# A change to a kernel

A Trainium2 kernel in raw Bass for eight cores. Each change is traced through the code before it is run; then its result is given, and at the end why.

## The inputs

From the reference program:

~~~python
D_MODEL = 2048
BATCH = 4
SEQ = 2048
DEPTH = 1
DEC_BATCH = 8
DEC_SEQ = 8
PAST_LEN = 16384
PAGE_SIZE = 128
N_HEADS_A = 8
HEAD_DIM = 128
D_ATTN = N_HEADS_A * HEAD_DIM
D_CONV = D_MODEL - D_ATTN
CONV_WIDTH = 31
DILATED_PATTERNS = ((128, 1), (512, 4), (2048, 16))
MAX_WINDOW = max(w for w, _ in DILATED_PATTERNS)
BAND_BLOCK = 128
D_FF = 4 * D_MODEL
D_IN = 3 * D_ATTN + 2 * D_CONV
LN_EPS = 1e-5
DN_ALPHA = (2 * DEPTH) ** 0.25
DN_BETA = (8 * DEPTH) ** -0.25
ATTN_SCALE = HEAD_DIM ** -0.5
kernel_name = 'hymba_dilated_attn_conformer_conv_decode_step'
def setup_inputs(seed: int = 0) -> dict:
    key = jax.random.key(seed)
    ks = jax.random.split(key, 18)
    n_buf = min(MAX_WINDOW, PAST_LEN)
    nrm = lambda k, shape, scale: jax.random.normal(k, shape, jnp.float32) * scale
    return {
        'x_prompt': nrm(ks[0], (BATCH, SEQ, D_MODEL), 1.0),
        'x_sample': nrm(ks[1], (DEC_BATCH, DEC_SEQ, D_MODEL), 1.0),
        'cache_k': nrm(ks[2], (DEPTH, DEC_BATCH, n_buf, N_HEADS_A, HEAD_DIM), 1.0),
        'cache_v': nrm(ks[3], (DEPTH, DEC_BATCH, n_buf, N_HEADS_A, HEAD_DIM), 1.0),
        'state_conv': nrm(ks[4], (DEPTH, DEC_BATCH, CONV_WIDTH - 1, D_CONV), 0.5),
        'w_in': nrm(ks[5], (DEPTH, D_MODEL, D_IN), D_MODEL ** -0.5),
        'w_dw': nrm(ks[6], (DEPTH, CONV_WIDTH, D_CONV), CONV_WIDTH ** -0.5),
        'b_dw': nrm(ks[7], (DEPTH, D_CONV), 0.02),
        'ln_conv_g': 1.0 + nrm(ks[8], (DEPTH, D_CONV), 0.02),
        'ln_conv_b': nrm(ks[9], (DEPTH, D_CONV), 0.02),
        'w_out': nrm(ks[10], (DEPTH, D_ATTN + D_CONV, D_MODEL), (D_ATTN + D_CONV) ** -0.5 * DN_BETA),
        'ln1_g': 1.0 + nrm(ks[11], (DEPTH, D_MODEL), 0.02),
        'ln1_b': nrm(ks[12], (DEPTH, D_MODEL), 0.02),
        'w_up': nrm(ks[13], (DEPTH, D_MODEL, D_FF), D_MODEL ** -0.5),
        'w_down': nrm(ks[14], (DEPTH, D_FF, D_MODEL), D_FF ** -0.5 * DN_BETA),
        'ln2_g': 1.0 + nrm(ks[15], (DEPTH, D_MODEL), 0.02),
        'ln2_b': nrm(ks[16], (DEPTH, D_MODEL), 0.02),
    }
~~~

## The kernel

This version passes the check below. Parts that the changes do not touch are left out, as marked.

~~~python
import numpy as np
import concourse.bass as bass
import concourse.mybir as mybir
from concourse.bass_utils import run_bass_kernel_spmd
F32 = mybir.dt.float32
BF16 = mybir.dt.bfloat16
AF = mybir.ActivationFunctionType
ALU = mybir.AluOpType
D = 2048
NP = 1024
NS = 8
NT = NP + NS
# ... lines 13 to 16 left out
SCALE = float(128.0 ** -0.5)
NX = 1064
CE = 1062
KG, GG, AG, VG, QG = 8, 32, 24, 16, 0
XT3 = [(0, 352), (352, 352), (704, 360)]
# ... lines 22 to 30 stand in the diff
KV_OF = [3, 2, 0, 1, 4, 3, 2, 0]
WO_SLOT = [8, 9, 12, 13, 3, 2, 0, 1, 10, 11, 6, 7, 4, 5, 14, 15]
class Marks:
    def __init__(self, nc, known):
        self.nc, self.known = nc, known
# ... lines 36 to 40 left out
    def up(self, name, *event, by=1):
        self.count[name] = self.count.get(name, 0) + by
        self.table[(name,) + event] = self.count[name]
        return self.sem(name), by
    def up16(self, name, *event):
        return self.up(name, *event, by=16)
    def at(self, name, *event):
        return 1 if self.known is None else self.known[(name,) + event]
# ... lines 49 to 51 left out
    def wait_ge(self, name, *event):
        value = self.marks.at(name, *event)
        if self.seen.get(name, 0) < value:
            self.seen[name] = value
            self.h.wait_ge(self.marks.sem(name), value)
# ... lines 57 to 67 left out
def att_order():
# ... lines 69 to 73 left out
    for n in range(len(items) + 3):
# ... lines 75 to 97 left out
        if n in wo_at:
            steps.append(("wo", wo, n))
            wo += 1
        while later and later[0][0] <= n:
            steps.append(later.pop(0)[1])
    return steps + [x[1] for x in later]
HALF = 516
# ... lines 105 to 112 stand in the diff
TEMPS = ("C21", "C22", "C11", "C12")
def weight_order():
    order = [("up0", 0, p) for p in range(4)] + [("U", 1, 0)] + [("D", 0, i) for i in range(4)]
    for b in range(1, 7):
# ... lines 117 to 137 left out
def back_order():
    steps, todo = [], []
# ... lines 140 to 144 left out
    def drain(n):
        for _ in range(min(n, len(todo))):
            steps.append(todo.pop(0))
# ... lines 148 to 150 left out
    for st in range(20):
        for t, dc in ((1, st), (2, st - 4)):
            if 0 <= dc < 16:
                steps.append(("out", t, dc))
                xr_load()
                if t == 2 and dc in (1, 3, 5, 13):
                    steps.append(("wp", (1, 3, 5, 13).index(dc)))
        if st == 0:
            steps.append(("stat", 0))
            todo += norm_order(0)
        elif st == 17:
            drain(99)
# ... lines 163 to 169 stand in the diff
            p, fc = i // 2, i // 2 + 4 * (i % 2)
            steps.append(("up0", fc, t))
            if t == 0:
                if i == 1:
                    drain(99)
                    steps.append(("stat", 2))
                    todo += norm_order(2)
                drain(4)
                if i == 7:
                    drain(99)
# ... lines 180 to 220 left out
    def norm_step(n_norm, n_out):
        drain(n_norm)
# ... lines 223 to 273 left out
        for ti in range(3):
# ... lines 275 to 298 left out
def _build(nc, M):
    def din(name, shape):
        return nc.dram_tensor(name, list(shape), F32, kind="ExternalInput").ap()
# ... lines 302 to 304 left out
    xoA_d = din("xoA", [128, 16, XA])
    xoB_d = din("xoB", [128, 16, NX - XA])
    xc_d = din("xc", [128, 16, NP])
    winP_d = din("winP", [40, 128, 2048])
    winF_d = din("winF", [128, 4 * 2048])
    woutP_d = din("woutP", [16, 128, 2048])
# ... lines 311 to 318 stand in the diff
    ckT_d = din("ckT", [1024, 2048])
    ck_d = din("ck", [2048, 1024])
    cv_d = din("cv", [2048, 1024])
    cvP_d = din("cvP", [8, 128, 2048])
    scT_d = din("scT", [1024, 30])
    sc_d = din("sc", [30, 1024])
# ... lines 325 to 341 left out
    def at(name, off, shape, dt):
        return nc.alloc_sbuf_tensor_at(name, list(shape), dt, offset=off).ap()
    XC = region(33280)
# ... lines 345 to 347 left out
    CV = region(36256)
    SL = region(24576)
    TMP = region(11392)
# ... lines 351 to 353 left out
    def small(name, shape, dt, nbytes):
        t = at(name, so[0], shape, dt)
        so[0] += (nbytes + 31) // 32 * 32
        return t
    ident_b = small("ident_b", [128, 128], BF16, 256)
    ones_f = small("ones_f", [128, 128], F32, 512)
    ones_b = small("ones_b", [128, 128], BF16, 256)
    pch = small("pch_s", [128, 8, 34], F32, 1088)
    u32 = small("u32", [128, 8, 38], F32, 1216)
    KsT = small("KsT", [128, 8, 8], BF16, 128)
# ... lines 364 to 370 stand in the diff
    lnA = small("lnA", [128, 2, 16], F32, 128)
    eps_c = small("eps_c", [128, 1], F32, 4)
    assert so[0] <= SM + 7744, so[0] - SM
    psum = nc.alloc_psum_tensor("psum", [128, 8 * 512], F32).ap()
    banks = [psum[:, i * 512:(i + 1) * 512] for i in range(8)]
    slots = at("slots", SL, [128, 6, 16, 128], BF16)
    xo = at("xo_s", XO, [128, 16, NX], BF16)
    xc = at("xc_s", XC, [128, 16, NP], BF16)
    u_ext = at("u_ext", CV + 18784, [128, 8, 1092], BF16)
    cacc = at("cacc", CV, [128, 8, CE], F32)
    sig = [at("sig%d" % i, TMP + i * 1440, [128, 360], F32) for i in range(4)]
# ... lines 382 to 395 stand in the diff
    v16 = [at("v16_%d" % i, CV + i * 8192, [128, 16, 256], BF16) for i in range(2)]
    EP = [at("EP%d" % i, TMP + i * 1024, [128, 512], BF16) for i in range(6)]
    R_ = at("R_", TMP + 6144, [128, 512], F32)
    qc = [at("qc%d" % i, TMP + 8192 + i * 1024, [128, 512], BF16) for i in range(2)]
    ao_s = at("ao_s", TMP + 10240, [8, 512], BF16)
# ... lines 401 to 421 left out
    FB = front_banks()
# ... lines 423 to 426 left out
    S_BANK = {}
    for kind, *key in ATT:
        if kind in ("S", "sS", "sO", "sT"):
            S_BANK[(kind, key[0])] = len(S_BANK) % 4
# ... lines 431 to 438 stand in the diff
        return slots[:, sl, :, :]
    def pool_front(pool):
        def w_load(k):
            sl = WSLOT[k]
# ... lines 443 to 445 left out
            pool.h.dma_start(out=w_view(sl), in_=winP_d[WSEQ[k]].rearrange("p (c n) -> p c n", c=16)) \
                .then_inc(*M.up16("w%d" % sl, k))
        for g, (c0, c1) in enumerate(FIRST):
            src = winF_d[:, c0 * 512:c1 * 512].rearrange("p (k n) -> p k n", k=4)
            pool.h.dma_start(out=slots[:, 0:4, c0:c1, :].rearrange("p k c n -> p k (c n)"), in_=src) \
                .then_inc(*M.up16("first%d" % g, "w"))
            pool.h.dma_start(out=xo[:, c0:c1, 0:XA], in_=xoA_d[:, c0:c1, :]).then_inc(*M.up16("first%d" % g, "x"))
        for i in range(4):
            pool.h.dma_start(out=xo[:, 4 * i:4 * i + 4, XA:NX], in_=xoB_d[:, 4 * i:4 * i + 4, :]) \
                .then_inc(*M.up16("second%d" % i, 0))
        for k in range(4, 6):
            w_load(k)
        pool.h.dma_start(out=u_ext[:, :, 1054:1084], in_=scT_d.rearrange("(c p) j -> p c j", p=128)) \
# ... lines 459 to 465 stand in the diff
            if ch in (2, 3):
                hf = ch - 2
                pool.h.dma_start(out=xc[:, 8 * hf:8 * hf + 8, :], in_=xc_d[:, 8 * hf:8 * hf + 8, :]) \
                    .then_inc(*M.up16("xc%d" % hf, 0))
# ... lines 470 to 474 left out
        for h in range(4):
            w_load(36 + h)
            if h == 1:
# ... lines 478 to 480 left out
                pool.h.dma_start(out=masks, in_=mask_d).then_inc(*M.up16("mask", 0))
    def sample_load(pool, h):
# ... lines 483 to 488 left out
        pool.h.dma_start(out=kc[i], in_=ckT_d[h * 128:(h + 1) * 128, :]).then_inc(*M.up16("kv%d" % i, h, 0))
        pool.h.dma_start(out=vc[i][:, :, 0:128], in_=cvP_d[h].rearrange("p (t d) -> p t d", t=16)) \
            .then_inc(*M.up16("kv%d" % i, h))
    def pool_att(pool):
        for h in range(4):
            sample_load(pool, h)
        for kind, *key in ATT:
# ... lines 496 to 500 left out
            elif kind == "wo":
                k, n = key
                pool.wait_ge("em", n)
                if k == 0:
                    pool.wait_ge("silu", 2, 7)
# ... lines 506 to 513 left out
                pool.h.dma_start(out=wo[WO_SLOT[k]], in_=woutP_d[k]).then_inc(*M.up16("wo%d" % WO_SLOT[k], "wo", k))
        pool.wait_ge("att", "pv", N_OF[(7, 1, 5)])
        pool.wait_ge("em", N_OF[(7, 1, 5)])
        pool.wait_ge("qc", 7, 1)
        for k in range(10, 16):
            pool.h.dma_start(out=wo[WO_SLOT[k]], in_=woutP_d[k]).then_inc(*M.up16("wo%d" % WO_SLOT[k], "wo", k))
    def cache_copies(sp, i):
        for dst, src in ((ks_d, ck_d), (vs_d, cv_d)):
            sp.h.dma_start(out=dst[i * 255:(i + 1) * 255, :], in_=src[8 + i * 255:8 + (i + 1) * 255, :]) \
                .then_inc(*M.up16("copy", "last"))
        if i == 0:
            sp.h.dma_start(out=convs_d[0:22, :], in_=sc_d[8:30, :]).then_inc(*M.up16("copy", "last"))
    def sp_front(sp):
        sp.h.dma_start(out=pch, in_=pch_d).then_inc(*M.up16("pch", 0))
        sp.h.dma_start(out=lnT, in_=lnT_d).then_inc(*M.up16("lnT", 0))
        sp.wait_ge("u", 7, 2)
        sp.h.dma_start(out=convT_d, in_=u32).then_inc(*M.up16("convT", "last"))
        for h in range(8):
            for t, (t0, n) in enumerate(T3):
                ki = (3 * h + t) % 4
                sp.wait_ge("kc", h, t, 1)
                sp.h.dma_start(out=koutT_d[h * 128:(h + 1) * 128, t0:t0 + n], in_=kst[ki][:, :n]) \
                    .then_inc(*M.up16("kst%d" % ki, 3 * h + t))
# ... lines 537 to 540 left out
        for hp in range(4):
            for tt in range(8, 17):
# ... lines 543 to 549 left out
                sp.h.dma_start(out=od, in_=vst[vi][:rows, :]).then_inc(*M.up16("vst%d" % vi, 9 * hp + tt - 8))
                if tt == 15:
                    sp.h.dma_start(out=vscr_v[:, :, hp * 256:hp * 256 + 256], in_=VN[:, :, hp * 256:hp * 256 + 256]) \
                        .then_inc(*M.up16("vscr%d" % hp, 0))
        for vi in range(4):
            M.up("vst%d" % vi, "last", by=0)
    def v16_load(sp, hp):
        sp.wait_ge("vscr%d" % hp, 0)
        if hp < 2:
            sp.wait_ge("silu", 2, 7)
        else:
            sp.wait_ge("att", "pv", N_OF[(2 * hp - 3, 1, 5)])
        sp.h.dma_start(out=v16[hp % 2], in_=vscr_g[:, :, hp * 256:hp * 256 + 256]).then_inc(*M.up16("v16_%d" % (hp % 2), hp))
    def xr_load(sp, k):
# ... lines 564 to 566 left out
        t0, n = LT[t]
        sp.h.dma_start(out=xr[k % 5][:, :n], in_=xTP_d[dc][:, t0:t0 + n]).then_inc(*M.up16("xr%d" % (k % 5), k))
# ... lines 569 to 577 left out
    def pe_front(pe):
# ... lines 579 to 582 left out
        def group(out, pairs, event):
            n = len(pairs)
            for i, (l, r) in enumerate(pairs):
                mm = pe.h.matmul(out, l, r, start=(i == 0), stop=(i == n - 1))
            mm.then_inc(*M.up("pj", *event))
        for hf in range(2):
            for c in range(16):
# ... lines 590 to 593 left out
                for ch in range(2):
                    for x in "ga":
                        for ti in (2 * hf, 2 * hf + 1):
# ... lines 597 to 600 left out
                            mm = pe.h.matmul(ps(b, n), slots[:, 2 * ch + (x == "g"), c, :], xo[:, c, t0:t0 + n],
                                             start=(c == 0), stop=(c == 15))
                            if c == 15:
                                mm.then_inc(*M.up("pj", "gl", ch, ti, x))
                                held[b] = ("sg" if x == "g" else "u", ch, ti)
        for ch in range(2, 8):
# ... lines 607 to 630 left out
        for hp in range(4):
# ... lines 632 to 634 left out
            for tt in range(17):
# ... lines 636 to 641 left out
                    xs = [xo[:, c, 32 + (tt - 8) * 128:32 + (tt - 8) * 128 + rows] for c in range(16)]
                group(ps(b, 256, rows).rearrange("p (a n) -> p a n", a=2),
                      [(xs[c], slots[:, s0:s0 + 2, c, :]) for c in range(16)], ("v", hp, tt))
                held[b] = ("vc", hp, tt, 1 if tt >= 8 else 0)
# ... lines 646 to 652 stand in the diff
                held[b] = ("qt", h, ti)
                if (h, ti) == (3, 0):
                    for q, (t0_, n_) in enumerate(CT3):
                        for x, (src, done, freed) in enumerate(((S1, ("s1", 7, q), "cm"), (Q1, ("q1", 7, q), "cv"))):
                            b = FB[("st", q, x)]
# ... lines 658 to 664 left out
    def pe_att(pe, held):
# ... lines 666 to 668 left out
        for kind, *key in ATT:
            if kind == "S":
                n, h, f, b = key
                bi = S_BANK[("S", n)]
                bk = banks[bi]
                take(bi)
                pe.wait_ge("qt", h, 2)
                pe.wait_ge("kc", h, 4, 0)
# ... lines 677 to 691 stand in the diff
                n, h, f, b = key
                ob, db = 4 + f, 6 + f
                e = EP[n % 6]
                pe.wait_ge("em", n)
                if b == 0:
# ... lines 697 to 724 stand in the diff
                bi = S_BANK[("sS", h)]
                take(bi)
                pe.wait_ge("kv%d" % KV_OF[h], h)
                pe.wait_ge("qt", h, 2)
# ... lines 729 to 746 left out
            elif kind == "sT":
# ... lines 748 to 751 left out
                pe.wait_ge("ident", 0)
                trv = banks[bi].bitcast(BF16)
                for hh in range(4):
                    mm = pe.h.transpose(trv[:, hh * 8:(hh + 1) * 8], ao_s[0:8, hh * 128:(hh + 1) * 128], ident_b[0:8, 0:8])
                mm.then_inc(*M.up("att", "sT", h))
                held[bi] = ("oAs", h)
        return held
    def act_front(act):
        csq_of = {}
        def square(ch, q):
# ... lines 762 to 771 left out
            if i >= 2:
                act.wait_ge("q1", *csq_of[i - 2])
            act.h.activation(out=csq[i % 2][:, :n], in_=cacc[:, ch, t0:t0 + n], func=AF.Square) \
                .then_inc(*M.up("sq", ch, q))
# ... lines 776 to 784 stand in the diff
            t0, n = gl_tiles(ch)[ti]
            act.wait_ge("pj", "gl", ch, ti, "g")
            if ch < 2:
                if ti >= 2:
# ... lines 789 to 795 left out
        for h in range(8):
            for t, (t0, n) in enumerate(T3):
                b, ki, nk = FB[("k", h, t)], (3 * h + t) % 4, min(n, NP - t0)
                act.wait_ge("pj", "k", h, t)
                act.h.copy(out=KT[:, h, NP + t0:NP + t0 + nk], in_=ps(b, nk)).then_inc(*M.up("kc", h, t, 0))
# ... lines 801 to 804 left out
                act.h.copy(out=kst[ki][:, :n], in_=ps(b, n)).then_inc(*M.up("kc", h, t, 1))
                if t == 2:
                    act.h.copy(out=KsT[:, h, 0:8], in_=banks[b][:, nk:n]).then_inc(*M.up("kc", h, t, 2))
# ... lines 808 to 814 left out
        act.h.copy(out=u6c, in_=u_ext[:, 6, :]).then_inc(*M.up("u6c", 0))
        for hp in range(4):
            for tt in range(17):
                b, rows, g = FB[("v", hp, tt)], 128 if tt < 16 else 8, hp * 17 + tt
                act.wait_ge("pj", "v", hp, tt)
                if tt < 16:
                    act.h.copy(out=VN[:, tt, hp * 256:hp * 256 + 256], in_=ps(b, 256)).then_inc(*M.up("vc", hp, tt, 0))
                else:
                    act.wait_ge("ms", 3)
                    act.h.copy(out=Vs_new[0:8, 2 * hp:2 * hp + 2, 0:128],
                               in_=ps(b, 256, 8).rearrange("p (a n) -> p a n", a=2)).then_inc(*M.up("vc", hp, tt, 0))
                if tt >= 8:
                    i = 9 * hp + tt - 8
                    if i >= 4:
                        act.wait_ge("vst%d" % (i % 4), i - 4)
                    act.h.copy(out=vst[i % 4][:rows, :], in_=ps(b, 256, rows)).then_inc(*M.up("vc", hp, tt, 1))
                if 21 <= g < 39:
# ... lines 832 to 841 stand in the diff
                if k == 9:
                    for q, (c0, cn) in enumerate(CT3):
                        act.wait_ge("pj", "st", q, 0)
                        act.h.mul(out=S1[:, c0:c0 + cn], in_=ps(FB[("st", q, 0)], cn), mul=1.0 / 1024.0) \
                            .then_inc(*M.up("cm", q))
                    for q, (c0, cn) in enumerate(CT3):
# ... lines 848 to 850 left out
                        act.h.activation(out=v, in_=v, func=AF.Ln, bias=eps_c[:, 0:1]).then_inc(*M.up("cl", q))
                        act.wait_ge("cl", q)
                        act.h.activation(out=v, in_=v, func=AF.Exp, scale=-0.5).then_inc(*M.up("cr", q))
# ... lines 854 to 857 left out
    def act_att(act):
        for kind, *key in ATT:
# ... lines 860 to 868 left out
            elif kind == "norm":
# ... lines 870 to 873 left out
                act.h.activation(out=R_, in_=banks[6 + f], func=AF.Ln).then_inc(*M.up("lnd", h, f))
                act.wait_ge("lnd", h, f)
                act.h.activation(out=R_, in_=R_, func=AF.Exp, scale=-1.0).then_inc(*M.up("rd", h, f))
# ... lines 877 to 892 left out
    def dve_front(dve):
        taps = list(CONV)
        def tap(ch, j):
            o = cacc[:, ch, :]
            i_ = u6c[:, j:j + CE] if ch == 6 else u_ext[:, ch, j:j + CE]
            if j == 0:
                dve.wait_ge("pch", 0)
# ... lines 900 to 909 left out
                dve.h.tensor_scalar(out=o, in0=i_, scalar1=pch[:, ch, 0:1], scalar2=pch[:, ch, 31:32],
                                    op0=ALU.mult, op1=ALU.add).then_inc(*M.up("tap", ch, j))
# ... lines 912 to 919 left out
        def sum_piece(ch, q):
# ... lines 921 to 926 left out
            dve.h.tensor_tensor(out=S1[:, t0:t0 + n], in0=cacc[:, 0, t0:t0 + n] if ch == 1 else S1[:, t0:t0 + n],
                                in1=cacc[:, ch, t0:t0 + n], op=ALU.add).then_inc(*M.up("s1", ch, q))
# ... lines 929 to 941 left out
        dve.h.memset(ones_b, 1.0).then_inc(*M.up("ms", 1))
        dve.h.memset(eps_c, EPS).then_inc(*M.up("ms", 2))
        dve.h.memset(Vs_new[:, :, 128:129], 1.0).then_inc(*M.up("ms", 3))
        for ch, ti in GL:
# ... lines 946 to 971 left out
        for ch in (6, 7):
# ... lines 973 to 977 left out
        for q, (t0, n) in enumerate(CT3):
# ... lines 979 to 989 left out
        for q, (t0, n) in enumerate(CT3):
# ... lines 991 to 999 left out
        for i in (3, 2, 0, 1, 4):
            if i == 3:
                dve.wait_ge("pj", "q", 6, 2)
            elif i == 2:
                dve.wait_ge("silu", 2, 7)
# ... lines 1005 to 1010 left out
    def dve_att(dve):
        for kind, *key in ATT:
            if kind == "S":
                n, h, f, b = key
                if b == 0:
# ... lines 1016 to 1026 stand in the diff
                dve.wait_ge("att", "pv", N_OF[(h, f, 5)])
                dve.wait_ge("rd", h, f)
                dve.h.tensor_tensor(out=oA[f][:, h, 0:512], in0=banks[4 + f], in1=R_, op=ALU.mult) \
                    .then_inc(*M.up("oA", h, f))
            elif kind == "sS":
# ... lines 1032 to 1034 left out
                dve.wait_ge("msam", 0)
# ... lines 1036 to 1038 left out
            elif kind == "sO":
# ... lines 1040 to 1048 left out
                dve.h.tensor_scalar(out=ao_s[0:8, (h % 4) * 128:(h % 4 + 1) * 128], in0=o[0:8, 0:128],
                                    scalar1=rc[h % 4][0:8, 0:1], scalar2=None, op0=ALU.mult).then_inc(*M.up("ao", h))
# ... lines 1051 to 1095 left out
    def pool_back(pool):
# ... lines 1097 to 1102 left out
        for kind, *key in BACK:
# ... lines 1104 to 1111 left out
            elif kind == "wp":
                s, = key
                buf, name = w_buf(s)
                if s < 4:
                    pool.wait_ge("bk", "out", 2, (1, 3, 5, 13)[s])
# ... lines 1117 to 1122 left out
                pool.h.dma_start(out=buf, in_=src.rearrange("p (q n) -> p q n", q=4)).then_inc(*M.up16(name, "w", s))
# ... lines 1124 to 1138 left out
    def sp_back(sp):
        for kind, *key in BACK:
            if kind == "xr":
                xr_load(sp, key[0])
            elif kind == "hsave":
                i, = key
                sp.wait_ge("hT", 2 * i, 15)
                sp.wait_ge("pad", 0)
                sp.h.dma_start(out=hscr_d[i], in_=(cB[0] if i == 0 else oA[1]).rearrange("p c n -> p (c n)")) \
                    .then_inc(*M.up16("hsave%d" % i, 0))
            elif kind == "hload":
                sp.wait_ge("bk", "Ux", 6, 3, "M6")
                for i in range(2):
                    sp.wait_ge("hsave%d" % i, 0)
                    sp.h.dma_start(out=(cB[0] if i == 0 else oA[1]).rearrange("p c n -> p (c n)"), in_=hscr_d[i]) \
                        .then_inc(*M.up16("hload%d" % i, 0))
            elif kind == "copy":
                i, b = key
                sp.wait_ge("bk", "dn", b, 3, 2)
                cache_copies(sp, i)
            elif kind == "y":
# ... lines 1160 to 1162 left out
                sp.h.dma_start(out=yT_d[c * 128:(c + 1) * 128, t0:t0 + n], in_=acc[:, c, t0:t0 + n]) \
                    .then_inc(*M.up16("yout", "last"))
# ... lines 1165 to 1168 left out
        sp.wait_ge("copy", "last")
        sp.wait_ge("yout", "last")
    def pe_back(pe, held):
# ... lines 1172 to 1178 left out
        def wide(bank, terms, event):
            n = len(terms)
            for i, (w, x) in enumerate(terms):
                pe.h.matmul(banks[bank][:, 256:512], w, x[:, 0:256], start=(i == 0), stop=(i == n - 1))
                mm = pe.h.matmul(banks[bank + 1][:, 0:HALF - 256], w, x[:, 256:HALF], start=(i == 0), stop=(i == n - 1))
            mm.then_inc(*M.up("bk", *event))
        def narrow(out, terms):
            n = len(terms)
            for i, (w, x) in enumerate(terms):
                mm = pe.h.matmul(out, w, x, start=(i == 0), stop=(i == n - 1))
# ... lines 1189 to 1202 left out
        for step in BACK:
            kind, key = step[0], step[1:]
            if kind == "out":
# ... lines 1206 to 1211 left out
                pe.wait_ge("silu", 2, 7)
# ... lines 1213 to 1218 left out
                else:
                    narrow(ps(b, n), terms).then_inc(*M.up("bk", *step))
                hold(b, nb, ("acc",) + step)
            elif kind == "up0":
# ... lines 1223 to 1227 left out
                pe.wait_ge("hT", 2 * t, 15)
# ... lines 1229 to 1232 left out
            elif kind == "Ux":
# ... lines 1234 to 1237 left out
                pe.wait_ge("hT", 2, 15)
# ... lines 1239 to 1243 left out
            elif kind == "dn":
# ... lines 1245 to 1253 left out
                for p in range(4):
                    for q in ("C11", "C12", "C21", "C22"):
                        pe.wait_ge("hid", blk, p, q)
                    for f2 in range(2):
                        mm = pe.h.matmul(ps(b, n), w[:, (1, 0, 3, 2)[2 * h2 + f2], j % 2, p, :],
                                         hid[(4 * blk + p) % 5][:, f2, t0:t0 + n], start=(k == 0), stop=(k == 7))
                        k += 1
                mm.then_inc(*M.up("bk", *step))
                hold(b, 1, ("acc",) + step)
            elif kind == "up7":
# ... lines 1264 to 1272 left out
                for f in range(2):
                    x0, x1 = max(n0, f * HALF), min(n0 + n, (f + 1) * HALF)
                    if x0 < x1:
                        mm = narrow(banks[b][:, x0 - n0:x1 - n0],
# ... lines 1277 to 1293 left out
            elif kind == "peS":
# ... lines 1295 to 1299 left out
                mm = pe.h.matmul(ps(6, n), ones2, acc[:, DC7[i], t0:t0 + n], start=(i == 0), stop=(i == 15))
# ... lines 1301 to 1321 left out
    def act_back(act):
        for step in BACK:
# ... lines 1324 to 1348 left out
            elif kind == "hT":
# ... lines 1350 to 1353 left out
                act.h.activation(out=(oA if c < 8 else cB)[f][:, c % 8, t0 - f * HALF:t0 + n - f * HALF],
                                 in_=acc[:, c, t0:t0 + n], func=AF.Identity, scale=lnT[:, 0, c:c + 1], bias=lnT[:, 1, c:c + 1]) \
                    .then_inc(*M.up("hT", t, c))
            elif kind == "up0":
# ... lines 1358 to 1360 left out
                act.wait_ge("bk", *step)
# ... lines 1362 to 1367 left out
            elif kind == "cp":
                b, p, x = key
                act.wait_ge("bk", "Ux", b, p, x)
                act.wait_ge(*temp_before(b, p, COPY[x]))
                act.h.copy(out=temp_of(b, p, COPY[x]), in_=two(BB[("Ux", b, p, x)][0])).then_inc(*M.up("cp", *key))
# ... lines 1373 to 1384 left out
            elif kind == "up7":
# ... lines 1386 to 1388 left out
                act.wait_ge("bk", *step)
# ... lines 1390 to 1406 left out
            elif kind == "y":
# ... lines 1408 to 1411 left out
                act.h.activation(out=a, in_=a, func=AF.Identity, scale=lnT[:, 2, c:c + 1],
                                 bias=lnT[:, 3, c:c + 1]).then_inc(*M.up("y", t, c))
    def dve_back(dve):
# ... lines 1415 to 1424 left out
        dve.h.memset(oA[1][:, :, HALF:ROW], 0.0).then_inc(*M.up("pad", 0))
        for step in BACK:
            kind, key = step[0], step[1:]
            if kind == "out":
# ... lines 1429 to 1432 left out
                dve.wait_ge("bk", *step)
# ... lines 1434 to 1440 left out
            elif kind in ("stat", "statL"):
# ... lines 1442 to 1444 left out
                dve.h.tensor_tensor(out=v[:, :n], in0=S[:, :n], in1=S[:, :n], op=ALU.mult).then_inc(*M.up("ssq", kind, t))
                dve.wait_ge("ssq", kind, t)
                dve.wait_ge("bk", kind, t, 1)
                dve.h.scalar_tensor_tensor(out=v[:, :n], in0=stat_out(kind, t, 1), scalar=1.0 / D, in1=v[:, :n],
                                           op0=ALU.mult, op1=ALU.subtract).then_inc(*M.up("var", kind, t))
# ... lines 1450 to 1464 left out
            elif kind == "hsum":
                x, = key
                dve.wait_ge("hT", 2, 15)
# ... lines 1468 to 1474 left out
                elif x == "TC":
                    dve.wait_ge("bk", "up0", 7, 0)
# ... lines 1477 to 1479 left out
                else:
                    dve.wait_ge("bk", "up0", 7, 1)
# ... lines 1482 to 1493 left out
            elif kind == "uc":
# ... lines 1495 to 1506 left out
                elif x == "k":
                    dve.wait_ge("bk", "Ux", b, p, "M1")
                    dve.wait_ge("ud", b, p, "a")
                    ins = dve.h.tensor_tensor(out=C22, in0=M1, in1=C22, op=ALU.subtract)
                elif x == "g":
                    dve.wait_ge("bk", "Ux", b, p, "M1")
                    dve.wait_ge("ud", b, p, "a")
                    ins = dve.h.tensor_tensor(out=C11, in0=M1, in1=C11, op=ALU.add)
                elif x == "b":
                    dve.wait_ge("bk", "Ux", b, p, "M3")
                    dve.wait_ge("ud", b, p, "g5")
                    ins = dve.h.tensor_tensor(out=C12, in0=M3, in1=C12, op=ALU.add)
                elif x == "k3":
                    dve.wait_ge("bk", "Ux", b, p, "M3")
                    dve.wait_ge("ud", b, p, "k")
                    ins = dve.h.tensor_tensor(out=C22, in0=C22, in1=M3, op=ALU.add)
                elif x == "g7":
                    dve.wait_ge("bk", "Ux", b, p, "M7")
                    dve.wait_ge("ud", b, p, "g5")
                    ins = dve.h.tensor_tensor(out=C11, in0=C11, in1=M7, op=ALU.subtract)
                else:
                    dve.wait_ge("bk", "Ux", b, p, "M6")
# ... lines 1529 to 1531 left out
            elif kind == "dn":
# ... lines 1533 to 1535 left out
                dve.wait_ge("bk", *step)
                if blk == 0:
                    dve.wait_ge("hT", 2, 15)
# ... lines 1539 to 1548 left out
            elif kind == "dn7":
# ... lines 1550 to 1552 left out
                dve.wait_ge("bk", *step)
# ... lines 1554 to 1579 left out
        sp_front(sp)
        sp_att(sp)
        sp_back(sp)
    gpsimd_program()
    tensor_program()
# ... lines 1585 to 1591 stand in the diff
    dn = w_down.reshape(8, 2, 4, 128, 2, 4, 2, 128).transpose(0, 5, 3, 4, 1, 6, 2, 7)
    dn = np.stack([dn[:, :, :, 0, 1], dn[:, :, :, 0, 0], dn[:, :, :, 1, 1], dn[:, :, :, 1, 0]], axis=3)
    return np.ascontiguousarray(up).reshape(32, 128, 4096), np.ascontiguousarray(dn).reshape(32, 128, 4096)
def _mult(delta):
    delta = np.asarray(delta)
    m = ((delta >= 0) & (delta <= 128)).astype(np.float32)
    m += ((delta >= 0) & (delta <= 512) & (delta % 4 == 0)).astype(np.float32)
    m += ((delta >= 0) & (delta <= 2048) & (delta % 16 == 0)).astype(np.float32)
    return m
def _mult14(delta):
    delta = np.asarray(delta)
# ... lines 1603 to 1626 stand in the diff
    q = np.arange(8)[None, :]
    for j in range(16):
        msam[:, j, :] = _mult(2048 + q - (j * 128 + p))
    msam[:, 16, :] = _mult(q - p) * (p < 8)
    return msam.reshape(128, -1)
def kernel(x_prompt, x_sample, cache_k, cache_v, state_conv, w_in, w_dw, b_dw, ln_conv_g, ln_conv_b,
# ... lines 1633 to 1637 left out
    pc = np.concatenate([f(w_dw)[0].T, f(b_dw)[0][:, None], f(ln_conv_g)[0][:, None], f(ln_conv_b)[0][:, None]],
                        axis=1)
    pch = np.ascontiguousarray(pc.reshape(8, 128, 34).transpose(1, 0, 2))
    woutP = np.ascontiguousarray(w_out0.reshape(16, 128, 16, 128).transpose(2, 1, 0, 3)).reshape(16, 128, 2048)
# ... lines 1642 to 1648 stand in the diff
    tile_x = lambda a: np.ascontiguousarray(a.T.reshape(16, 128, -1).transpose(1, 0, 2))
    ident = np.eye(128, dtype=np.float32)
    in_maps = []
    for c in range(8):
        b, half = c // 2, c % 2
# ... lines 1654 to 1656 left out
        xTP = np.ascontiguousarray(xres[ORDER].T.reshape(16, 128, NT))
        ctx = x_prompt[b, 0:NP] if half == 1 else np.zeros((NP, D), np.float32)
        xo = tile_x(np.concatenate([ctx[NP - 32:], xres], axis=0))
        ck = cache_k[0, c].reshape(2048, 1024)
        cv = cache_v[0, c].reshape(2048, 1024)
# ... lines 1662 to 1668 stand in the diff
        ))
    nc = build_program()
    res = run_bass_kernel_spmd(nc, in_maps, core_ids=list(range(8)))
    R = res.results
    y_prompt = np.zeros((4, 2048, D), np.float32)
# ... lines 1674 to 1680 left out
    for c in range(8):
        b, half = c // 2, c % 2
# ... lines 1683 to 1699 left out
~~~

## The check

Each version is built for the chip and then run in the instruction-level simulator with its race detector on. The run must end, and the outputs must be finite and agree with the reference within bounds. A version can fail by a data race, a semaphore race, a deadlock, NaN or inf, wrong values, a read of memory that it has not written, or a refusal by the build. The simulator fills memory that was never written with NaN and refuses most reads of bytes that still belong to an earlier tile.

## Change 1, to the kernel above

~~~diff
--- before.py
+++ after.py
@@ -22,9 +22,13 @@
 XA = 536
 XT4 = [(0, 264), (264, 272), (536, 264), (800, 264)]
 FIRST = [(0, 4), (4, 8), (8, 12), (12, 14), (14, 16)]
-CT3 = [(0, 354), (354, 354), (708, 354)]
+CT3 = [(0, 352), (352, 352), (704, 358)]
+Q3 = [(0, 352), (352, 352), (704, 328)]
 T3 = [(0, 344), (344, 344), (688, 344)]
-SEGS = [[(0, 0, 4)], [(-1, 0, 4)], [(-2, 0, 3), (3, 3, 4)], [(-4, 0, 1), (1, 1, 4)], [(-3, 0, 2), (2, 2, 4)]]
+SEGS = [[(0, 0, 5), (5, 5, 8)], [(-1, 0, 4), (4, 4, 8)], [(-2, 0, 3), (3, 3, 8)],
+        [(-3, 0, 2), (2, 2, 7), (7, 7, 8)], [(-4, 0, 1), (1, 1, 6), (6, 6, 8)]]
+STRIP = [5, 1, 2, 3, 4]
+MW = 13 * 64
 WSEQ = [g + ch for ch in range(8) for g in (AG, GG)] + [KG + h for h in range(8)] + [VG + h for h in range(8)] \
     + [QG + h for h in range(8)]
 WSLOT = [k % 6 for k in range(24)] + [0, 1, 2, 3, 0, 1, 2, 3] * 2
@@ -105,8 +109,6 @@
 ROW = 520
 LT = [(0, 516), (516, 344), (860, 172)]
 TL = [(0, 392), (392, 344), (736, 184), (920, 112)]
-SILU_PIECES = [[(0, 354, 0, 0)], [(354, 512, 0, 354), (512, 708, 1, 0)],
-               [(708, 1024, 1, 196), (1054, 1058, 0, 512), (1058, 1062, 1, 512)]]
 DC7 = [dc for i in range(4) for dc in (2 * i, 2 * i + 1, 2 * i + 8, 2 * i + 9)]
 PRODUCT = {"M2": ("X2", "B11"), "M4": ("A22", "TC"), "M1": ("X1", "TA"), "M5": ("X5", "B22"), "M3": ("A11", "TB"),
            "M7": ("X7", "TE"), "M6": ("X6", "TD")}
@@ -163,7 +165,7 @@
             steps.append(("stat", 1))
             todo += norm_order(1)
         else:
-            drain(2 if todo and todo[0][0] == "hT" else 1)
+            drain(2)
     steps.append(("hsave", 0))
     for t in range(2):
         for i in range(8):
@@ -311,8 +313,7 @@
     wupP_d = din("wupP", [32, 128, 4096])
     wdnP_d = din("wdnP", [32, 128, 4096])
     pch_d = din("pch", [128, 8, 34])
-    mask_d = din("mask", [128, 7, 512])
-    val_d = din("val", [128, 2, 128])
+    mask_d = din("mask", [128, 2 * MW + 512])
     msam_d = din("msam", [128, 17 * 8])
     ident_d = din("ident", [128, 128])
     lnT_d = din("lnT", [128, 4, 16])
@@ -364,7 +365,6 @@
     Vs_new = small("Vs_new", [8, 8, 129], BF16, 2064)
     msam = small("msam_s", [128, 17 * 8], BF16, 272)
     Es = [small("Es%d" % i, [128, 144], BF16, 288) for i in range(2)]
-    val = small("val_s", [128, 2, 128], BF16, 512)
     rc = [small("rc%d" % i, [128, 1], F32, 4) for i in range(4)]
     so[0] = SM + 7200
     lnT = small("lnT_s", [128, 4, 16], F32, 256)
@@ -382,14 +382,15 @@
     kst = [at("kst%d" % i, TMP + i * 1376, [128, 344], F32) for i in range(4)]
     S1 = at("S1", TMP + 5696, [128, CE], F32)
     Q1 = at("Q1", TMP + 1440, [128, CE], F32)
-    csq = [at("csq%d" % i, TMP + i * 9952, [128, 354], F32) for i in range(2)]
+    csq = [at("csq%d" % i, TMP + i * 9952, [128, 358], F32) for i in range(2)]
     KT = at("KT", KTO, [128, 8, 2048], BF16)
     VN = at("VN", VNO, [128, 16, 1024], BF16)
     vst = [at("vst%d" % i, SL + 16384 + i * 1024, [128, 256], F32) for i in range(4)]
     u6c = at("u6c", SL + 20480, [128, 1092], BF16)
-    masks = at("masks", SL + 16448, [128, 7, 512], BF16)
+    masks = at("masks", SL + 16448, [128, 2 * MW + 512], BF16)
     QT = at("QT", XC, [128, 8, NT], BF16)
     cB = [at("cB%d" % i, XC + 16640 + i * 8320, [128, 8, ROW], BF16) for i in range(2)]
+    cB_both = at("cB_both", XC + 16640, [128, 2, 8, ROW], BF16)
     kv_off = [XO + 16640, XO + 24896, CV + 25152, SL, SL + 8224]
     kc = [at("kc%d" % i, o, [128, 2048], BF16) for i, o in enumerate(kv_off)]
     vc = [at("vc%d" % i, o + 4096, [128, 16, 129], BF16) for i, o in enumerate(kv_off)]
@@ -431,8 +432,14 @@
     N_OF = {tuple(s[2:]): s[1] for s in ATT if s[0] == "S"}
     def ps(bank, n, p=128):
         return banks[bank][:p, :n]
-    def cls(ap):
-        return ap.rearrange("p (x r) -> p r x", r=16)
+    def cls(ap, r=16):
+        return ap.rearrange("p (x r) -> p r x", r=r)
+    def by_half(ap):
+        return ap.rearrange("p (x f r) -> p x f r", f=2, r=8)
+    def mask_of(b, f):
+        if b == 5:
+            return masks[:, 2 * MW:2 * MW + 512]
+        return masks[:, f * MW + 64 * STRIP[b]:f * MW + 64 * STRIP[b] + 512]
     def sig_of(ch, ti):
         return sig[2 * ch + ti % 2 if ch < 2 else ti]
     def w_view(sl):
@@ -459,7 +466,6 @@
             .then_inc(*M.up16("ust", 0))
         pool.h.dma_start(out=ident_b, in_=ident_d).then_inc(*M.up16("ident", 0))
         pool.h.dma_start(out=msam, in_=msam_d).then_inc(*M.up16("msam", 0))
-        pool.h.dma_start(out=val, in_=val_d).then_inc(*M.up16("val", 0))
         for ch in range(8):
             w_load(6 + 2 * ch)
             w_load(7 + 2 * ch)
@@ -646,7 +652,7 @@
         for h in range(8):
             sl = WSLOT[32 + h]
             pe.wait_ge("w%d" % sl, 32 + h)
-            for ti, (t0, n) in enumerate(T3):
+            for ti, (t0, n) in enumerate(Q3):
                 b = FB[("q", h, ti)]
                 take(b)
                 group(ps(b, n), [(slots[:, sl, c, :], xo[:, c, 32 + t0:32 + t0 + n]) for c in range(16)], ("q", h, ti))
@@ -677,15 +683,15 @@
                 if b < 5:
                     qv = QT[:, h, f * 512:(f + 1) * 512]
                     for rel, i0, i1 in SEGS[b]:
-                        j = 8 + 4 * f + rel
-                        mm = pe.h.matmul(bk[:, i0 * 128:i1 * 128], KT[:, h, j * 128:(j + 1) * 128],
-                                         qv[:, i0 * 128:i1 * 128], start=True, stop=True)
+                        j = 8 + rel
+                        mm = pe.h.matmul(bk[:, i0 * 64:i1 * 64], KT[:, h, j * 128:(j + 1) * 128],
+                                         qv[:, i0 * 64:i1 * 64], start=True, stop=True)
                 else:
                     kv = cls(KT[:, h, :])
                     pe.wait_ge("qc", h, f)
-                    for r in range(16):
-                        mm = pe.h.matmul(bk[:, r * 32:(r + 1) * 32], kv[:, r, :],
-                                         qc[f][:, r * 32:(r + 1) * 32], start=True, stop=True)
+                    for r in range(8):
+                        mm = pe.h.matmul(bk[:, r * 64:(r + 1) * 64], kv[:, 8 * f + r, :],
+                                         qc[f][:, r * 64:(r + 1) * 64], start=True, stop=True)
                 mm.then_inc(*M.up("att", "s", n))
                 held[bi] = ("ep", n)
             elif kind == "PV":
@@ -697,28 +703,23 @@
                     take(ob)
                     take(db)
                     pe.wait_ge("ms", 1)
-                    pe.wait_ge("val", 0)
                     pe.wait_ge("vc", h // 2, 15, 1)
                 if b == 5:
-                    pe.h.matmul(cls(banks[db]), val[:, 1, :], e.rearrange("p (r x) -> p r x", r=16),
+                    pe.h.matmul(cls(banks[db], 8), ones_b, e.rearrange("p (r x) -> p r x", r=8),
                                 start=False, stop=True).then_inc(*M.up("att", "dn", n))
                     pe.wait_ge("v16_%d" % (h // 2 % 2), h // 2)
-                    for r in range(16):
-                        mm = pe.h.matmul(cls(banks[ob])[:, r, :], v16[h // 2 % 2][:, r, h % 2 * 128:(h % 2 + 1) * 128],
-                                         e[:, r * 32:(r + 1) * 32], start=False, stop=(r == 15))
+                    for r in range(8):
+                        mm = pe.h.matmul(cls(banks[ob], 8)[:, r, :],
+                                         v16[h // 2 % 2][:, 8 * f + r, h % 2 * 128:(h % 2 + 1) * 128],
+                                         e[:, r * 64:(r + 1) * 64], start=False, stop=(r == 7))
                     held[ob] = ("oA", h, f)
                     held[db] = ("lnd", h, f)
                 else:
-                    if f == 1 or b == 0:
-                        pe.h.matmul(banks[db], ones_b, e, start=(b == 0), stop=False)
-                    else:
-                        for rel, i0, i1 in SEGS[b]:
-                            pe.h.matmul(banks[db][:, i0 * 128:i1 * 128], val[:, 0, :] if rel < 0 else ones_b,
-                                        e[:, i0 * 128:i1 * 128], start=False, stop=False)
+                    pe.h.matmul(banks[db], ones_b, e, start=(b == 0), stop=False)
                     for rel, i0, i1 in SEGS[b]:
-                        j = 8 + 4 * f + rel
-                        mm = pe.h.matmul(banks[ob][:, i0 * 128:i1 * 128], VN[:, j, h * 128:(h + 1) * 128],
-                                         e[:, i0 * 128:i1 * 128], start=(b == 0), stop=False)
+                        j = 8 + rel
+                        mm = pe.h.matmul(banks[ob][:, i0 * 64:i1 * 64], VN[:, j, h * 128:(h + 1) * 128],
+                                         e[:, i0 * 64:i1 * 64], start=(b == 0 and i0 == 0), stop=False)
                 mm.then_inc(*M.up("att", "pv", n))
             elif kind == "sS":
                 h = key[0]
@@ -776,9 +777,14 @@
         def silu(q, ch):
             t0, n = CT3[q]
             act.wait_ge("cn", q, "m", ch // 4)
-            for a0, a1, f, o0 in SILU_PIECES[q]:
-                act.h.activation(out=cB[f][:, ch, o0:o0 + a1 - a0], in_=cacc[:, ch, a0:a1], func=AF.Silu,
-                                 bias=pch[:, ch, 33:34], scale=pch[:, ch, 32:33]).then_inc(*M.up("silu", q, ch))
+            n = min(n, NP - t0)
+            pieces = [(cB_both[:, :, ch, t0 // 2:(t0 + n) // 2].rearrange("p f (x r) -> p x f r", r=8),
+                       by_half(cacc[:, ch, t0:t0 + n]))]
+            if q == 2:
+                pieces.append((cB_both[:, :, ch, 512:HALF], cacc[:, ch, CE - NS:CE].rearrange("p (f s) -> p f s", f=2)))
+            for o, i_ in pieces:
+                act.h.activation(out=o, in_=i_, func=AF.Silu, bias=pch[:, ch, 33:34], scale=pch[:, ch, 32:33]) \
+                    .then_inc(*M.up("silu", q, ch))
         act.wait_ge("lnT", 0)
         act.h.mul(out=lnA, in_=lnT[:, 0:2, :], mul=ALPHA).then_inc(*M.up("lnA", 0))
         for ch, ti in GL:
@@ -832,10 +838,13 @@
                     square((g - 21) // 3, (g - 21) % 3)
         order = [(q, ch) for q in range(3) for ch in range(8)]
         for h in range(8):
-            for ti, (t0, n) in enumerate(T3):
-                k = 3 * h + ti
+            for ti, (t0, n) in enumerate(Q3):
+                k, b, nk = 3 * h + ti, FB[("q", h, ti)], min(n, NP - t0)
                 act.wait_ge("pj", "q", h, ti)
-                act.h.copy(out=QT[:, h, t0:t0 + n], in_=ps(FB[("q", h, ti)], n)).then_inc(*M.up("qt", h, ti))
+                act.h.copy(out=QT[:, h, 0:NP].rearrange("p (f x r) -> p x f r", f=2, r=8)[:, t0 // 16:(t0 + nk) // 16],
+                           in_=by_half(ps(b, nk))).then_inc(*M.up("qt", h, ti))
+                if nk < n:
+                    act.h.copy(out=QT[:, h, NP:NT], in_=banks[b][:, nk:n]).then_inc(*M.up("qt", h, ti))
                 if k in (6, 7, 8):
                     square(6, k - 6)
                     square(7, k - 6)
@@ -1016,11 +1025,11 @@
                     dve.wait_ge("qt", h, 2)
                     if h:
                         dve.wait_ge("att", "s", N_OF[(h - 1, f, 5)])
-                    dve.h.tensor_copy(out=qc[f].rearrange("p (r x) -> p r x", r=16),
-                                      in_=cls(QT[:, h, f * 512:(f + 1) * 512])).then_inc(*M.up("qc", h, f))
+                    dve.h.tensor_copy(out=qc[f].rearrange("p (r x) -> p r x", r=8),
+                                      in_=cls(QT[:, h, f * 512:(f + 1) * 512], 8)).then_inc(*M.up("qc", h, f))
                 dve.wait_ge("mask", 0)
                 dve.wait_ge("ep", n)
-                dve.h.tensor_tensor(out=EP[n % 6], in0=EP[n % 6], in1=masks[:, b if b < 5 else 5 + f, :], op=ALU.mult) \
+                dve.h.tensor_tensor(out=EP[n % 6], in0=EP[n % 6], in1=mask_of(b, f), op=ALU.mult) \
                     .then_inc(*M.up("em", n))
             elif kind == "norm":
                 h, f = key
@@ -1585,7 +1594,8 @@
     scalar_program()
     vector_program()
     sync_program()
-ORDER = np.concatenate([np.arange(512), NP + np.arange(4), 512 + np.arange(512), NP + 4 + np.arange(4)])
+ORDER = np.concatenate([a for f in range(2) for a in
+                        ((16 * np.arange(64)[:, None] + 8 * f + np.arange(8)).reshape(-1), NP + 4 * f + np.arange(4))])
 def _quadrants(w_up, w_down):
     up = w_up.reshape(2, 8, 128, 8, 2, 4, 128).transpose(3, 5, 2, 4, 0, 1, 6)
     up = np.stack([up[:, :, :, 0, 1], up[:, :, :, 0, 0], up[:, :, :, 1, 1], up[:, :, :, 1, 0]], axis=3)
@@ -1603,24 +1613,18 @@
     m = ((delta >= 0) & (delta <= 128)).astype(np.float32)
     m += ((delta >= 0) & (delta <= 512) & (delta % 4 == 0)).astype(np.float32)
     return m
-def _masks():
+def _masks(half):
     p = np.arange(128)[:, None]
-    c = np.arange(128)[None, :]
-    mask = np.zeros((128, 7, 512), np.float32)
-    for b in range(5):
-        for (rel, i0, i1) in SEGS[b]:
-            for i in range(i0, i1):
-                mask[:, b, i * 128:(i + 1) * 128] = _mult14(128 * (i - rel) + c - p)
-    x = np.arange(512)[None, :] % 32
+    c = np.arange(64)[None, :]
+    mask = np.zeros((128, 2 * MW + 512), np.float32)
     for f in range(2):
-        mask[:, 5 + f, :] = (p <= 64 + 32 * f + x).astype(np.float32)
+        for k in range(13):
+            if k >= 5 or half == 1:
+                mask[:, f * MW + 64 * k:f * MW + 64 * (k + 1)] = \
+                    _mult14(128 * (k % 5) + c // 8 * 16 + 8 * f + c % 8 - p)
+    x = np.arange(512)[None, :] % 64
+    mask[:, 2 * MW:] = (p <= 64 + x) & ((p >= 64) | (half == 1))
     return mask
-def _valid(half):
-    v = np.ones((128, 2, 128), np.float32)
-    if half == 0:
-        v[:, 0, :] = 0.0
-        v[0:64, 1, :] = 0.0
-    return v
 def _msam():
     p = np.arange(128)[:, None]
     msam = np.zeros((128, 17, 8), np.float32)
@@ -1642,7 +1646,6 @@
     wupP, wdnP = _quadrants(w_up0, w_down0)
     lnT = np.ascontiguousarray(np.stack([f(a)[0].reshape(16, 128).T for a in (ln1_g, ln1_b, ln2_g, ln2_b)], axis=1))
     msam = _msam()
-    mask = _masks()
     winP = np.ascontiguousarray(w_in0.reshape(16, 128, 40, 128).transpose(2, 1, 0, 3)).reshape(40, 128, 2048)
     first = winP[WSEQ[:4]].reshape(4, 128, 16, 128).transpose(1, 0, 2, 3)
     winF = np.ascontiguousarray(np.concatenate([first[:, :, c0:c1].reshape(128, -1) for c0, c1 in FIRST], axis=1))
@@ -1662,7 +1665,7 @@
         in_maps.append(dict(
             xTP=xTP, xc=tile_x(ctx), xoA=np.ascontiguousarray(xo[:, :, :XA]), xoB=np.ascontiguousarray(xo[:, :, XA:]),
             winP=winP, winF=winF, woutP=woutP, wupP=wupP, wdnP=wdnP, pch=pch, lnT=lnT,
-            mask=mask, val=_valid(half), msam=msam, ident=ident,
+            mask=_masks(half), msam=msam, ident=ident,
             ckT=np.ascontiguousarray(ck.T), ck=ck, cv=cv,
             cvP=np.ascontiguousarray(cv.reshape(16, 128, 8, 128).transpose(2, 1, 0, 3)).reshape(8, 128, 2048),
             scT=np.ascontiguousarray(state_conv[0, c].T), sc=state_conv[0, c],
~~~

### Trace

1. Hunks in diff order.
- Constants: `CT3` is recut, `Q3`, `STRIP`, `MW` are new, `SEGS` is in 64-column units.
- `SILU_PIECES` goes; `back_order` always does `drain(2)`.
- The `mask` input becomes [128, 2176]; `val` (input, SBUF, DMA, semaphore) goes.
- `csq` widens to 358; `masks` is reshaped; `cB_both` aliases `cB`.
- Helpers: `cls(ap, r)`, `by_half`, `mask_of`.
- PE: q groups use `Q3`; S and PV are recut; the denominator uses only `ones_b`.
- ACT: `silu` and the QT copy scatter into halves. DVE: `qc` and the mask operand.
- Host: `ORDER`, `_masks(half)`, `_valid` removed, input map.

2. What does a query half now mean? `QT[:, h, 0:NP].rearrange("p (f x r) -> p x f r", f=2, r=8)` places column f*512+8x+r from position 16x+8f+r. First tile: t0=0, nk=352, x 0:22; the source `by_half(ps(b, 352))` is 22x2x8. Second: x 22:44. Third: nk=min(328, 320)=320, x 44:64, 20x2x8; shapes agree. The other 8 columns go from `banks[b][:, 320:328]` to `QT[:, h, 1024:1032]`. Q3 ends at 1032, and `xo` is read up to 32+1032=1064=NX. All QT bytes are written.

3. The last tile raises `qt` twice under event (h, 2). Can a waiter pass between them? `up` stores `self.table[...] = self.count[name]`, so the second call overwrites with the larger value: 4 for h=0. `pe.wait_ge("qt", h, 2)`, the `qc` wait and the bank release `held[b] = ("qt", h, ti)` all take the later value. The bank is not handed back early.

4. Do the segments cover every needed block? A 64-column unit i covers positions 128i to 128i+127 of one half, so it needs key blocks i-4 to i. Unit 0: rel 0, -1, -2, -3, -4. Unit 4: 0, 4, 3, 2, 1. Unit 5: 5, 4, 3, 2, 1. Unit 7: 5, 4, 3, 7, 6. Each is the exact set, and every b spans units 0 to 8. `j = 8 + rel` runs from 4 to 15, inside 16 blocks of KT and VN.

5. Masks: unit i of pass b reads strip k=STRIP[b]+i, with difference k%5. b=0: k=5..12 gives 0,1,2,3,4,0,1,2, equal to i-rel from step 4. b=3: k=3..10 gives 3,4,0,1,2,3,4,0; wanted 3,4 for rel -3, 0..4 for rel 2, 0 for rel 7: equal. b=4: 4,0,1,2,3,4,0,1: equal. b=1 and b=2 follow alike. Strips k<5 occur only where rel<0, so `if k >= 5 or half == 1` zeroes exactly the missing context. The largest slice ends at 64*13=832=MW. The column formula `c // 8 * 16 + 8 * f + c % 8` agrees with step 2.

6. Dilated pass. `qc` is regrouped to (r, x), r=8, x=64. For r, keys are `kv[:, 8 * f + r, :]`, 128 keys at stride 16, and moving columns r*64 to r*64+64; last r=7 ends at 512. Delta is 16*(64+x-p), at most 16*127, so `p <= 64 + x` is the right condition, and `(p >= 64) | (half == 1)` drops the context half. PV writes `cls(banks[ob], 8)[:, r, :]`, columns 8x+r, with v16 class 8f+r. The denominator output and `e` are both [128, 8, 64].

7. PSUM bits in PV. Is the second segment at b=0 safe with start False? First: columns 0:320, start True; by the Trainium skill's PSUM page this clears the bits of the whole 2 KiB bank in the written quadrants, here all four. Second: columns 320:512 find clear bits and overwrite. With start on both, the second would have cleared the first's bits; `start=(b == 0 and i0 == 0)` avoids that. Later b accumulate everywhere. The denominator starts with one 512-wide matmul. S segments are each complete after one matmul, so the repeated start does no harm.

8. Removing `val`: for half 0 the masked `e` is zero in both numerator and denominator, while the diagonal keeps the denominator positive. `ones_b` is guarded by `pe.wait_ge("ms", 1)`. No printed use of `val` remains.

9. Mask storage: 2176*2=4352 bytes from SL+16448 to SL+20800, smaller than the earlier 7168, so it lies within the range which the mask DMA already had to guard. `mask_d` and `masks` are both [128, 2176]; the cast is issued from gpsimd, which is allowed. DVE waits `mask` before reading; b=5 uses 1664:2176.

10. `CT3` ends at 704+358=1062=CE. `csq[0]` is 1432 bytes, below Q1 at 1440. `csq[1]` ends at 9952+1432=11384, inside the 11392 of TMP. S1 ends at 9944, below 9952. PSUM pieces of 358 fp32 fit one bank.

11. SiLU: n is 352, 352, 320; outputs are `t0 // 2` slices 0:176, 176:352, 352:512, viewed 22x2x8, 22x2x8, 20x2x8, matching `by_half(cacc[...])`. The sample piece is cacc 1054:1062 as 2x4 into 512:516. Columns 1024:1054 are rightly skipped. `cB_both` at XC+16640 with 8320 bytes per half coincides with `cB[0]`, `cB[1]`. Both `silu` increments at q=2 come under the final event, and PE waits `silu`, 2, 7 before reading.

12. q=0 now also writes `cB[1]`, earlier than before. Could PE still be reading `xc` there? SiLU waits `cn`, which needs the variance and mean steps; those need the `st` matmuls, issued inside q head 3. The V groups precede them in PE order, and the tensor page says matmuls complete in program order. So the reads are over. QT likewise waits for `pj` of a q group.

13. Operand legality: ACT operands have a partition dim and three free dims; the SBUF page names a 4-D layout. bf16 writes go to SBUF, PSUM is only read. DVE reads two SBUF tensors, both starting at partition 0.

14. `ORDER`: per half, 512 positions 16x+8f+r, then four samples, 516=HALF. It permutes `xTP` like `oA` and `cB`. The host lines that put y back are left out; an inverse through `ORDER` cannot be confirmed there.

15. `drain(2)`: the same steps are emitted, only some norm steps earlier, still after `("stat", 0)`; every engine walks the same BACK. An early `hT` of t=0 overwrites columns of half 0, while the `out` steps still running, t=1 and 2, start at 516 and read half 1. `drain(99)` at st 17 still clears the rest before `stat` 1. No cycle shows.

16. Weighing: nothing printed fails. The riskiest new access is the second b=0 PV segment without start, closed by `start=(b == 0 and i0 == 0)` and the bank-wide clear. The residual doubt is in unseen lines, chiefly the output reordering and bank tables. The forecast is a pass.

Verdict before the run: it passes the check (chance of passing: 86 in 100).

### Result

The version read memory that it had not written, or went out of bounds.

~~~text
RuntimeError: Attempt to read data for sbuf tensor cB0_86 (id: 49) accessed memory that's potentially conflicting with
  - cB_both_88 (line 344, 
~~~

## Trying a fix

The message refuses a read through `cB0_86`, id 49, because its bytes may belong to `cB_both_88`. The text is cut after that second tensor's "line 344,", so the reading instruction is not shown. Change 1 allocates `cB_both` at `XC + 16640`, over `cB[0]` and `cB[1]` at `XC + 16640 + i * 8320`. The new `silu` writes `cB_both`, while later readers such as the `hsave` DMA, and likely the `out` matmuls, still name `cB`. Step 11 matched the addresses, but equal addresses leave two owners. One allocation has to serve writers and readers. Making each `cB[i]` a slice of `cB_both` supplies that for every use at once and keeps the scattered SiLU. No other printed place writes through one new alias and reads through another.

~~~diff
--- before.py
+++ after.py
@@ -390,6 +390,6 @@
     masks = at("masks", SL + 16448, [128, 2 * MW + 512], BF16)
     QT = at("QT", XC, [128, 8, NT], BF16)
-    cB = [at("cB%d" % i, XC + 16640 + i * 8320, [128, 8, ROW], BF16) for i in range(2)]
     cB_both = at("cB_both", XC + 16640, [128, 2, 8, ROW], BF16)
+    cB = [cB_both[:, i, :, :] for i in range(2)]
     kv_off = [XO + 16640, XO + 24896, CV + 25152, SL, SL + 8224]
     kc = [at("kc%d" % i, o, [128, 2048], BF16) for i, o in enumerate(kv_off)]
~~~

Every write and read of the two halves now goes through one tensor at unchanged addresses: 8 * 520 * 2 = 8320 bytes per half. The slice keeps steps 520 and 1, so `rearrange("p c n -> p (c n)")` still merges. No semaphore or count changes. The remaining risk is a second fault hidden by the early stop, in the recut attention, the earlier norm steps or the unseen host reordering. A pass is likelier. Chance of passing: 85 in 100.

The patched version passed the check.

The run confirms that one allocation for both halves passes the check. The patch was not run on a chip. It only quiets the check: bytes, strides and waits stay the same, and nothing is given up. The try names `hsave` as a later reader through `cB`, but it does not read SiLU's values: `sp.wait_ge("hT", 2 * i, 15)` puts it after `hT` has rewritten columns 0 to 515 of `cB[0]` through `cB[f]`. The `out` matmuls remain a guess at left-out operands.

## Why change 1 failed

The rule is the one stated under the check: most reads of bytes that still belong to an earlier tile are refused. Ownership goes by the allocation written through, not by the address. Before the change SiLU wrote `cB[f][:, ch, ...]`, the allocation that its readers name.

Only the checker objects: PE waits for `silu`, 2, 7, whose last count covers the final piece, and the bytes are the intended ones.

The trace in hindsight. Step 11 had the deciding fact in hand: "`cB_both` at XC+16640 with 8320 bytes per half coincides with `cB[0]`, `cB[1]`." It treated equal addresses as enough and never asked under which name the bytes are written and then read. The printed code gave the warning: SiLU's output is `cB_both[:, :, ch, ...]`, while `cB` stays a separate allocation, and PE waits for the SiLU values with `silu`, 2, 7 in the `out` steps.

Step 16's "nothing printed fails" therefore passed over the two printed allocations, and it named the wrong riskiest access. The second b=0 PV segment is sound by the bank-wide clear, and the patched version keeps it. Step 12's "PE still be reading `xc`" looked at ordering only, and the runs do not contradict its conclusion. The recounts of 4352 mask bytes, 1432 `csq` bytes and the strips hold.

To carry over. When a change adds a second allocation over a live buffer's bytes in raw placed SBUF, check that each read uses the allocation that last wrote those bytes; matching offsets do not suffice for this checker, while views of one allocation do.
